# A change to a kernel

A Trainium2 kernel in raw Bass. Each change is traced through the code before it is run; then its result is given, and at the end why.

## The inputs

From the reference program:

~~~python
D_MODEL = 1024
BATCH = 1
SEQ = 2048
DEPTH = 1
CHUNK = 64
PLE_DIM = 256
CONV_DIM = 512
CONV_WIDTH = 31
N_HEADS = 8
N_KV_HEADS = 2
HEAD_DIM = 64
ATTN_DIM = N_HEADS * HEAD_DIM
KV_DIM = N_KV_HEADS * HEAD_DIM
GROUP = N_HEADS // N_KV_HEADS
WINDOW = 128
WINDOW_CHUNKS = WINDOW // CHUNK
ROPE_THETA = 10000.0
D_FF = 2816
FFN_CONV_WIDTH = 3
N_BRANCHES = 2
EPS = 1e-6
IN_DIM = 2 * CONV_DIM + ATTN_DIM + 2 * KV_DIM + N_BRANCHES * D_MODEL
kernel_name = "hybrid_conformer_swa_sink_gated_block"
_drawn_inputs = setup_inputs
def setup_inputs(seed: int = 0) -> dict:
    key = jax.random.key(seed)
    ks = jax.random.split(key, 24)
    L, D = DEPTH, D_MODEL
    gain = lambda k, n: 1.0 + _normal(k, (L, n), 0.05)
    return {
        "x": _normal(ks[0], (BATCH, SEQ, D), 1.0),
        "p": _normal(ks[1], (DEPTH, BATCH, SEQ, PLE_DIM), 1.0),
        "positions": (jnp.arange(SEQ, dtype=jnp.int32)[None, :]
                      + jax.random.randint(ks[2], (BATCH, 1), 0, 1024, dtype=jnp.int32)),
        "g_pre_mix": gain(ks[3], D),
        "w_in": _normal(ks[4], (L, D, IN_DIM), D ** -0.5),
        "conv_dw_w": _normal(ks[5], (L, CONV_WIDTH, CONV_DIM), CONV_WIDTH ** -0.5),
        "conv_dw_b": _normal(ks[6], (L, CONV_DIM), 0.02),
        "conv_ln_g": gain(ks[7], CONV_DIM),
        "conv_ln_b": _normal(ks[8], (L, CONV_DIM), 0.02),
        "w_conv_out": _normal(ks[9], (L, CONV_DIM, D), CONV_DIM ** -0.5),
        "attn_sinks": _normal(ks[10], (L, N_HEADS), 1.0),
        "w_attn_out": _normal(ks[11], (L, ATTN_DIM, D), ATTN_DIM ** -0.5),
        "w_out": _normal(ks[12], (L, D, D), D ** -0.5),
        "g_post_mix": gain(ks[13], D),
        "g_pre_ffn": gain(ks[14], D),
        "w_up": _normal(ks[15], (L, D, 2 * D_FF), D ** -0.5),
        "ffn_dw_w": _normal(ks[16], (L, FFN_CONV_WIDTH, D_FF), FFN_CONV_WIDTH ** -0.5),
        "ffn_dw_b": _normal(ks[17], (L, D_FF), 0.02),
        "w_down": _normal(ks[18], (L, D_FF, D), D_FF ** -0.5),
        "g_post_ffn": gain(ks[19], D),
        "w_ple": _normal(ks[20], (L, PLE_DIM, D), PLE_DIM ** -0.5),
        "w_ple_gate": _normal(ks[21], (L, D, D), D ** -0.5),
    }
def setup_inputs(seed=0):
    import zlib
    import numpy as np
    out = dict(_drawn_inputs(seed))
    spreads = {}
    factors = {'conv_ln_b': 3.695, 'attn_sinks': 8.0, 'ffn_dw_b': 5.066}
    for name, (base, spread) in spreads.items():
        noise = np.random.default_rng([zlib.crc32(name.encode()), seed]).standard_normal(out[name].shape)
        drawn = base * np.exp(spread * noise) if base else spread * noise
        out[name] = __import__('jax').numpy.asarray(drawn.astype(out[name].dtype))
    for name, factor in factors.items():
        out[name] = (out[name] * factor).astype(out[name].dtype)
    return out
~~~

## The kernel

This version passes the check below. Parts that the changes do not touch are left out, as marked.

~~~python
from contextlib import ExitStack
import numpy as np
import concourse.bass as bass
from concourse import mybir
F32 = mybir.dt.float32
F32R = mybir.dt.float32r
I32 = mybir.dt.int32
ALU = mybir.AluOpType
ACT = mybir.ActivationFunctionType
AX = mybir.AxisListType
ds = bass.ds
P = 128
# ... lines 13 to 25 left out
CH = 64
# ... lines 27 to 29 left out
FB = (0, 8, 16, NF)
# ... lines 31 to 33 left out
EPS = 1e-6
SCALE = HD ** -0.5
SLOTS = 3
B_GLU = 0
B_QKV = B_GLU + 2 * NC
B_GA = B_QKV + PAIRS + 2
B_MRG = B_GA + KD_
B_WO = B_MRG + 2 * KD_
B_UP = [0, 0, 0]
B_DN = [0, 0, 0]
_at = B_WO + KD_
for _q in range(3):
    _n = FB[_q + 1] - FB[_q]
    B_UP[_q], B_DN[_q] = _at, _at + 2 * _n
    _at += 2 * _n + _n * KD_ // 8
B_WP = _at
B_PG = B_WP + NP * KD_ // 8
NB = B_PG + KD_
assert NB == 122
GB_BLOCK = [B_MRG + i for i in (0, 1, 3, 5, 8, 9, 12, 13)]
AT_BLOCK = [B_MRG + i for i in (2, 6, 10, 14)]
CV_BLOCK = [B_MRG + i for i in (4, 7, 11, 15)]
FIRST_MERGE = [b for i in range(4) for b in (GB_BLOCK[2 * i], GB_BLOCK[2 * i + 1], AT_BLOCK[i])] + CV_BLOCK
def block_order():
    order = [(0, b) for b in range(B_GLU, B_GA)]
    for c in range(CHUNKS):
        order += [(c, b) for b in range(B_GA, B_MRG)]
        order += [(c, b) for b in (FIRST_MERGE if c == 0 else range(B_MRG, B_WO))]
        order += [(c, b) for b in range(B_WO, B_UP[0])]
        if c + 1 == CHUNKS:
            order.append((c, B_WP))
        if c + 1 < CHUNKS:
            order += [(c + 1, b) for b in range(B_GLU, B_QKV)]
        for q in range(3):
            ahead = 2 if q < 2 else 0
            order += [(c, b) for b in range(B_UP[q] + (2 if q else 0), B_DN[q])]
            order += [(c, B_DN[q] + FN + b) for b in range(ahead)]
            if c + 1 < CHUNKS and q == 2:
                order.append((c + 1, B_QKV))
            order += [(c, b) for b in range(B_DN[q], B_UP[q + 1] if q < 2 else B_WP)]
        if c + 1 < CHUNKS:
            order += [(c + 1, b) for b in range(B_QKV + 1, B_GA)]
        order += [(c, b) for b in range(B_WP + (c + 1 == CHUNKS), NB)]
    return order
ORDER = block_order()
PLACE = {cb: n for n, cb in enumerate(ORDER)}
FRESH = []
LOADED = []
STORED = []
_seen, _loads, _stores = set(), [0] * SLOTS, [0] * SLOTS
_count = 0
for _n, (_c, _b) in enumerate(ORDER):
    _fresh = _b not in _seen
# ... lines 87 to 94 stand in the diff
COLS = {}
def _col(name, n):
    COLS[name] = sum(w for _, w in COLS.values()), n
for _name, _n in (("g_pre_mix", KD_), ("conv_w", NC * TAPS), ("conv_b", NC), ("ln_g", NC), ("ln_b", NC),
                  ("g_post_mix", KD_), ("g_pre_ffn", KD_), ("ffn_w", NF * 3), ("ffn_b", NF), ("g_post_ffn", KD_),
                  ("sinks", 2 * PAIRS), ("inv_freq", 1), ("sin_sign", 1), ("eps", 1)):
    _col(_name, _n)
NCOL = sum(w for _, w in COLS.values())
X, LN, POST, PRE, PF = range(5)
def norm_order():
    order = [(X, 0), (LN, 0)]
    for c in range(CHUNKS):
        if c + 1 < CHUNKS:
            order.append((X, c + 1))
        order += [(POST, c), (PRE, c)]
        if c + 1 < CHUNKS:
            order.append((LN, c + 1))
        order.append((PF, c))
    return order
SUM_AT = {key: n for n, key in enumerate(norm_order())}
def summed_in_parts(key):
    return key[1] > (key[0] == X) if key[0] in (X, LN) else key[1] + 1 < CHUNKS
PART_AT = {key: n for n, key in enumerate(key for key in norm_order() if summed_in_parts(key))}
LAST_DIRECT = (X, 0), (POST, CHUNKS - 1), (PF, CHUNKS - 1)
SQ_AT = {}
_count = 0
for _key in SUM_AT:
    SQ_AT[_key] = _count
    _count += NC if _key[0] == LN else KD_
TWO_PI = 2 * np.pi
C1 = 6.28125
C2 = float(np.floor((TWO_PI - C1) * 2 ** 20) / 2 ** 20)
C3 = float(np.float32(TWO_PI - C1 - C2))
MAGIC = 1.5 * 2 ** 23
PI_IN = 3.1415925
def build_kernel(nc, x, p, positions, weights, columns, identity, split_weights, out):
    with ExitStack() as ctx:
        top = [(nc.sbuf_base + 63) // 64 * 64]
        def region(nbytes):
            at = top[0]
            top[0] += (nbytes + 63) // 64 * 64
            assert top[0] <= nc.sbuf_usable_end, top[0]
            return at
        def sb(name, shape, dt, at=None):
# ... lines 139 to 148 stand in the diff
        ca_hi = sb("ca_hi", [P, KD_, T], F32R, at)
        ca_lo = sb("ca_lo", [P, KD_, T], F32R, at + 16 * K)
        f_hi = sb("f_hi", [P, FN, T], F32R, at)
        f_lo = sb("f_lo", [P, FN, T], F32R, at + 16 * K)
        ple_first = sb("ple_first", [P, 6, T], F32, at + 16 * K)
        ple_rest = sb("ple_rest", [P, 2, T], F32, at + 8 * K)
        at = region(32 * K)
        y_hi = sb("y_hi", [P, KD_, T], F32R, at)
        y_lo = sb("y_lo", [P, KD_, T], F32R, at + 16 * K)
        h = sb("h", [P, KD_, T], F32)
        at = region(16 * K)
        gate_a = sb("gate_a", [P, KD_, T], F32, at)
        acc = sb("acc", [P, KD_, T], F32, at)
        at = region(4 * (NC * (HALO + T) + NC * T))
        conv_in = sb("conv_in", [P, NC, HALO + T], F32, at)
        conv_acc = sb("conv_acc", [P, NC, T], F32, at + 4 * NC * (HALO + T))
        x_in = sb("x_in", [P, KD_, T], F32, at)
        ple_last = sb("ple_last", [P, KD_, T], F32, at)
        conv_halo = sb("conv_halo", [P, NC, HALO], F32)
        ffn_halo = sb("ffn_halo", [P, NF, 2], F32)
        ffn_edge = sb("ffn_edge", [P, NF, 2], F32)
        ffn_et = sb("ffn_et", [P, NF], F32)
        kT = sb("kT", [P, CH + T], F32)
        v_odd = sb("v_odd", [P, TT, P], F32)
        v_even = sb("v_even", [P, TT + 1, P], F32)
        at = region(2 * K)
        v_feat = sb("v_feat", [P, T], F32, at)
        r_last = sb("r_last", [P, T], F32, at)
        at = region(8 * K)
        q_block = sb("q_block", [P, SUB, PAIRS, CH], F32, at)
        g_conv = sb("g_conv", [P, 2, T], F32, at)
        g_act = sb("g_act", [P, 2, T], F32, at + 4 * K)
        gate_b = sb("gate_b", [P, 2, T], F32, at)
        part_a = sb("part_a", [P, 2, T], F32, at + 4 * K)
        at = region(4 * K)
        sin_t = sb("sin_t", [P, T], F32, at)
        cos_t = sb("cos_t", [P, T], F32, at + 2 * K)
        trig = sb("trig", [P, 2, T], F32, at)
        at = region(4 * K)
        rope_a = sb("rope_a", [P, 2, T], F32, at)
        f_tmp = sb("f_tmp", [P, 2, T], F32, at)
        prob = sb("prob", [P, 2, PAIRS, P], F32, at)
        part_b = sb("part_b", [P, 2, T], F32, at)
        glu_sg = sb("glu_sg", [P, 2, T], F32, at)
        ple_sg = sb("ple_sg", [P, 2, T], F32, at)
        at = region(4 * K)
        rope_b = sb("rope_b", [P, 2, T], F32, at)
        probT = sb("probT", [P, 2, PAIRS, P], F32, at)
        y_tmp = sb("y_tmp", [P, 2, T], F32, at)
        ple_t = sb("ple_t", [P, 2, T], F32, at)
        at = region(6 * K)
        angle = sb("angle", [P, T], F32, at)
        turns = sb("turns", [P, T], F32, at + 2 * K)
        pos_i = sb("pos_i", [P, T], I32, at + 4 * K)
        at = region(4 * K)
# ... lines 204 to 208 left out
        at = region(2 * K)
# ... lines 210 to 220 left out
        at = region(32 * 7)
# ... lines 222 to 228 left out
        ps = ctx.enter_context(nc.psum_tensor("ps", [P, 8, T], F32))
# ... lines 230 to 243 left out
        def column(name, i=0):
            first, n = COLS[name]
            return col[:, first + i:first + i + 1]
        def column_range(name):
            first, n = COLS[name]
            return col[:, first:first + n]
# ... lines 250 to 253 left out
        def sum_bank(kind, c):
            return BC if kind != X else 6 if c == 1 else XS
# ... lines 256 to 267 left out
            return AT_BANK if c == 0 and i % 2 else CV_BANK
        def ple_bank(c, j):
            return ((1, 6) if c + 1 < CHUNKS else (6, 4))[j % 2]
        def ple_tile(c, j):
            return ple_last[:, j] if c + 1 == CHUNKS else ple_first[:, j] if j < 6 else ple_rest[:, j - 6]
        def dn_done(q, j):
            return B_DN[q] + ((FB[q + 1] - FB[q]) * (j + 1) - 1) // 8
        def up_done(t, half):
            return up_block(1) + 1 if t < 2 else up_block(t) + half
        ident_loaded = sem("ident_loaded")
        const_loaded, xh_loaded, pos_loaded, p_loaded, out_stored = map(
            sem, ("const_loaded", "xh_loaded", "pos_loaded", "p_loaded", "out_stored"))
        x_loaded = [sem(f"x_loaded_{t}") for t in range(TT)]
        w_loaded = [sem(f"w_loaded_{i}") for i in range(SLOTS)]
        w_stored = [sem(f"w_stored_{i}") for i in range(SLOTS)]
        setup = sem("setup")
        block_done = sem("block_done")
        w_hi_ready = sem("w_hi_ready")
        w_lo_ready = sem("w_lo_ready")
        u_scaled, u_hi_ready, u_lo_ready = map(sem, ("u_scaled", "u_hi_ready", "u_lo_ready"))
        row_root, row_square, row_step, bc_ready, s_hi_ready, s_lo_ready = map(
            sem, ("row_root", "row_square", "row_step", "bc_ready", "s_hi_ready", "s_lo_ready"))
        sq_ready, ss_added, ss_zeroed, ssum_done = map(sem, ("sq_ready", "ss_added", "ss_zeroed", "ssum_done"))
        trig_step, trig_ready, trig_done = map(sem, ("trig_step", "trig_ready", "trig_done"))
        glu_sig, glu_done, halo_in, halo_out, conv_tap = map(sem, ("glu_sig", "glu_done", "halo_in", "halo_out", "conv_tap"))
        rope_swapped, rope_step, rope_done, k_halo, v_out, vt_done, v_step, v_ready = map(
            sem, ("rope_swapped", "rope_step", "rope_done", "k_halo", "v_out", "vt_done", "v_step", "v_ready"))
        qk_done, sm_step, sm_ready, exp_done, pn_step, pn_ready, t_done, pt_ready, \
            pv_done, ao_hi, ao_lo, gate_a_ready = map(sem, (
                "qk_done", "sm_step", "sm_ready", "exp_done", "pn_step", "pn_ready",
                "t_done", "pt_ready", "pv_done", "ao_hi", "ao_lo", "gate_a_ready"))
        ln_summed, mean_ready, ln_centred, ln_scaled, silu_ready, c_hi, c_lo = map(
            sem, ("ln_summed", "mean_ready", "ln_centred", "ln_scaled", "silu_ready", "c_hi", "c_lo"))
        gate_b_ready, part_a_ready, merged, yt_ready, y_hi_ready, y_lo_ready, y2_out = map(
            sem, ("gate_b_ready", "part_a_ready", "merged", "yt_ready", "y_hi_ready", "y_lo_ready", "y2_out"))
        mid_step, h_mid, u2_ready, u2_hi, u2_lo = map(sem, ("mid_step", "h_mid", "u2_ready", "u2_hi", "u2_lo"))
        r_ready, gate_scaled, val_scaled = map(sem, ("r_ready", "gate_scaled", "val_scaled"))
        halo_kept, edge_step, edge_ready, tap0_ready, tap1_done, conv3_done, gelu_ready, ft_ready, f_hi_ready, f_lo_ready = map(
            sem, ("halo_kept", "edge_step", "edge_ready", "tap0_ready", "tap1_done", "conv3_done", "gelu_ready", "ft_ready",
                  "f_hi_ready", "f_lo_ready"))
        dn_first, dn_acc, dn_tile, p_hi, p_lo = map(
            sem, ("dn_first", "dn_acc", "dn_tile", "p_hi", "p_lo"))
        h3_step, h3_mid, h3_hi, h3_lo, ple_done, ple_out, ple_sig, ple_mul, out_ready = map(
            sem, ("h3_step", "h3_mid", "h3_hi", "h3_lo", "ple_done", "ple_out", "ple_sig", "ple_mul", "out_ready"))
        SETUPS = 7
        ones_rounded = sem("ones_rounded")
        block = ctx.enter_context(nc.Block())
        @block.sync
        def _(sp):
            sp.dma_start(col[:, :], columns).then_inc(const_loaded, 16)
            def load_x(c, k):
                sp.dma_start(x_in[:, 2 * k:2 * k + 2], x[c, :, 2 * k:2 * k + 2]).then_inc(x_loaded[k], 16)
            def load_h(c, k):
# ... lines 321 to 326 stand in the diff
                if n >= SLOTS:
                    sp.wait_ge(block_done, n - SLOTS + 1)
# ... lines 329 to 348 stand in the diff
            for n in range(len(ORDER)):
                c, b = ORDER[n]
                if n >= SLOTS and FRESH[n - (SLOTS - 1)]:
                    store_block(n - (SLOTS - 1))
                rows_with = (AT_BLOCK[3], CV_BLOCK[0], CV_BLOCK[1], CV_BLOCK[2]) if c == 0 else range(B_MRG + 9, B_MRG + 9 + TT)
                if c + 1 < CHUNKS and b in rows_with:
                    sp.wait_ge(silu_ready, (c + 1) * NC)
                    load_x(c + 1, rows_with.index(b))
                if 0 <= n - PLACE[0, B_WO + KD_ - 1] < TT:
                    sp.wait_ge(y_lo_ready, KD_)
                    load_h(0, n - PLACE[0, B_WO + KD_ - 1])
                if c and 0 <= b - (B_MRG + 2) < TT:
                    sp.wait_ge(out_stored, c * 16 * KD_)
                    load_h(c, b - (B_MRG + 2))
                if c + 1 == CHUNKS and b == B_WO:
                    sp.wait_ge(c_lo, CHUNKS * NC)
                    sp.dma_start(p_feat[:, :, :], p[c]).then_inc(p_loaded, 16)
                if b == B_UP[0] + SLOTS + 3:
                    sp.wait_ge(u2_lo, c * KD_ + KD_)
                    sp.dma_start(p_feat[:, :, :], p[c]).then_inc(p_loaded, 16)
                    if c + 1 < CHUNKS:
                        load_positions(c + 1)
                load_block(n)
                if n == SLOTS - 1:
                    sp.dma_start(ident[:, :], identity).then_inc(ident_loaded, 16)
                    store_block(0)
        @block.gpsimd
        def _(pool):
            for n in range(len(ORDER)):
# ... lines 378 to 388 stand in the diff
            copy = nc.scalar.activation
            act.wait_ge(const_loaded, 16)
            act.wait_ge(setup, SETUPS)
            def done(c, b):
                act.wait_ge(block_done, PLACE[c, b] + 1)
            def square(kind, c, j, src, slot):
                q = SQ_AT[kind, c] + j
                act.wait_ge(ss_added, q + 1)
                copy(sq[:, slot], src, ACT.Square).then_inc(sq_ready, 1)
            def sum_round(kind, c):
                act.wait_ge(ss_added, SQ_AT[kind, c] + (NC if kind == LN else KD_) + 2)
                copy(s_hi[:, :], ssum[:, :], ACT.Copy).then_inc(s_hi_ready, 1)
            def sum_root(kind, c, count):
                if summed_in_parts((kind, c)) and kind != LN:
                    sum_round(kind, c)
                act.wait_ge(ssum_done, SUM_AT[kind, c] + 1)
                copy(r_row[:, :], ps[:, sum_bank(kind, c)], ACT.Abs_reciprocal_sqrt, bias=column("eps"),
                     scale=1.0 / count).then_inc(row_root, 1)
                act.wait_ge(row_root, SUM_AT[kind, c] + 1)
                copy(sq[:, 0], r_row[:, :], ACT.Square).then_inc(row_square, 1)
            def x_squares(c, first, end):
                for j in range(first, end):
                    act.wait_ge(x_loaded[j // 2], (c + 1) * 16)
                    square(X, c, j, x_in[:, j], j % 2)
            def x_norm(c):
                x_squares(c, 0, KD_)
                sum_root(X, c, D)
            def u_tile(c, f):
                if c and f == 0:
                    done(c - 1, GB_BLOCK[KD_ - 1])
                act.wait_ge(u_scaled, c * KD_ + f + 1)
                copy(u_hi[:, f], u_tmp[:, f % 2], ACT.Copy).then_inc(u_hi_ready, 1)
            def glu_gate(c, j):
                done(c, B_GLU + 2 * j + 1)
                if j >= 2:
                    act.wait_ge(glu_done, c * NC + j - 1)
                copy(glu_sg[:, j % 2], ps[:, GLU_BANK[j][1]], ACT.Sigmoid).then_inc(glu_sig, 1)
            def sines(c):
                act.wait_ge(trig_ready, c * 2 + 1)
                copy(sin_t[:, :], trig[:, 0], ACT.Sin, scale=column("sin_sign")).then_inc(trig_done, 1)
                act.wait_ge(trig_ready, c * 2 + 2)
                copy(cos_t[:, :], trig[:, 1], ACT.Sin).then_inc(trig_done, 1)
            def rope_swap(c, j):
                done(c, B_QKV + j)
                if j >= 2:
                    act.wait_ge(rope_done, c * (PAIRS + 1) + j - 1)
                for q in range(4):
                    last = copy(rope_b[32 * q:32 * q + 32, j % 2], ps[32 * (q ^ 1):32 * (q ^ 1) + 32, qk_bank(c, j)],
                                ACT.Copy)
                last.then_inc(rope_swapped, 1)
            def value_out(c):
                done(c, B_QKV + PAIRS + 1)
                copy(v_feat[:, :], ps[:, V_BANK], ACT.Copy).then_inc(v_out, 1)
# ... lines 442 to 487 left out
            def centred_squares(c, first, end):
                for j in range(first, end):
                    act.wait_ge(ln_centred, c * NC + j + 1)
                    square(LN, c, j, conv_acc[:, j], j % 2)
            def silu(c, first, end):
                for j in range(first, end):
# ... lines 494 to 661 left out
                        warm_root()
                    act.wait_ge(dn_acc, c * 2 * KD_ + KD_ + j + 1)
                    square(PF, c, j, acc[:, j], j % 2)
                sum_root(PF, c, D)
                if more:
                    rope_swap(c + 1, 0)
                    rope_swap(c + 1, 1)
                    h3_tile(c, 0)
                    for j in range(1, PAIRS - 1):
                        h3_tile(c, 2 * j - 1)
                        h3_tile(c, 2 * j)
                        rope_swap(c + 1, j + 1)
                    rope_swap(c + 1, PAIRS)
                    h3_tile(c, 5)
                    ple_evict(c, 0)
                    ple_evict(c, 1)
                    h3_tile(c, 6)
                    ple_evict(c, 2)
                    ple_evict(c, 3)
                    value_out(c + 1)
                    for j in range(4, KD_):
                        ple_evict(c, j)
                    h3_tile(c, 7)
                    value_rows(c + 1)
                else:
                    for j in range(4, 7):
                        ple_evict(c, j)
                    for j in range(KD_):
                        h3_tile(c, j)
                        if j == 0:
                            ple_evict(c, 7)
                for j in range(4):
                    ple_gate(c, j)
                if more:
                    silu(c + 1, 0, NC)
                for j in range(4, KD_):
                    ple_gate(c, j)
                    if j == 4:
                        store(c, 0)
                    store(c, j - 3)
            for f in range(5, KD_):
                store(CHUNKS - 1, f)
            act.wait_ge(out_stored, CHUNKS * 16 * KD_)
        @block.tensor
        def _(pe):
            pe.wait_ge(const_loaded, 16)
            pe.wait_ge(setup, SETUPS)
            def ready(c, b):
                n = PLACE[c, b]
                if FRESH[n]:
                    pe.wait_ge(w_lo_ready, FRESH[n])
                else:
# ... lines 714 to 730 stand in the diff
                    for k in range(8):
                        if k == 4 and between is not None:
                            between()
                        by_rounded(ps[:, bank], c, b, k, hi[:, k], lo[:, k], k == 0)
                    ready(c, b)
                    for k in range(8):
                        last = by_remainder(ps[:, bank], c, b, k, hi[:, k], k == 7)
                    last.then_inc(block_done, 1)
                    return
                ready(c, b)
                for k in range(8):
                    if k == 4 and between is not None:
                        between()
                    last = product(ps[:, bank], c, b, k, hi[:, k], lo[:, k], k == 0, k == 7)
                last.then_inc(block_done, 1)
            def by_tile(c, b, banks, hi, lo, hi_there, lo_there, count, between=None):
                n = len(banks)
                if FRESH[PLACE[c, b]]:
                    for i in range(n):
                        if 2 * i == n and between is not None:
                            between()
                        ks = range(i * 8 // n, (i + 1) * 8 // n)
                        rounded_there(c, b + i)
                        for k in ks:
                            first = k * n % 8
# ... lines 756 to 765 stand in the diff
                                last = by_remainder(ps[:, banks[o]], c, b + i, k * n % 8 + o, hi[:, k], k == 7)
                        last.then_inc(block_done, 1)
                    return
                for k in range(8):
                    if k == 4 and between is not None:
                        between()
                    if k % (8 // n) == 0:
                        ready(c, b + k * n // 8)
# ... lines 774 to 784 stand in the diff
            def warm_up(n):
                for _ in range(n):
                    nc.tensor.matmul(ps[:, BC], ones[:, :], v_even[:, 0:TT].rearrange("p t n -> p (t n)"), start=True, stop=True)
            def token_sums(kind, c):
                bank = ps[:, sum_bank(kind, c)]
                if summed_in_parts((kind, c)):
                    pe.wait_ge(ones_rounded, 1)
                    pe.wait_ge(s_hi_ready, PART_AT[kind, c] + 1)
                    nc.tensor.matmul(bank, ones_r[:, :], s_hi[:, :], start=True, stop=False)
                    pe.wait_ge(s_lo_ready, PART_AT[kind, c] + 1)
                    nc.tensor.matmul(bank, ones_r[:, :], s_lo[:, :], start=False, stop=True).then_inc(ssum_done, 1)
                else:
                    pe.wait_ge(ss_added, SQ_AT[kind, c] + (NC if kind == LN else KD_) + 2)
                    nc.tensor.matmul(bank, ones[:, :], ssum[:, :], start=True, stop=True).then_inc(ssum_done, 1)
            def sums_but_last(kind, c):
                pe.wait_ge(y2_out, c * KD_ + 4)
                pe.wait_ge(ss_added, SQ_AT[kind, c] + KD_ - 1 + 2)
                nc.tensor.matmul(ps[:, BC], ones[:, :], ssum[:, :], start=True, stop=False)
            def sums_of_last(kind, c):
                pe.wait_ge(sq_ready, SQ_AT[kind, c] + KD_)
                nc.tensor.matmul(ps[:, BC], ones[:, :], sq[:, (KD_ - 1) % 2], start=False, stop=True).then_inc(ssum_done, 1)
            def glu_pair(c, j, between=None):
                if j == 2:
                    pe.wait_ge(glu_done, c * NC + 1)
                by_tile(c, B_GLU + 2 * j, GLU_BANK[j], u_hi, u_lo, u_hi_ready, u_lo_ready, c * KD_, between)
            def queries_keys(c):
                for j in range(PAIRS + 1):
                    if c == 0:
                        pe.wait_ge(glu_done, (2, 2, 3, 3, 4)[j])
                    full_block(c, B_QKV + j, qk_bank(c, j), u_hi, u_lo)
                full_block(c, B_QKV + PAIRS + 1, V_BANK, u_hi, u_lo)
            def value_rows(c):
                if c == 0:
                    pe.wait_ge(ident_loaded, 16)
                pe.wait_ge(v_out, c + 1)
                for t in range(TT):
                    last = nc.tensor.transpose(ps[:, V_BANK, P * t:P * t + P], v_feat[:, P * t:P * t + P], ident[:, :])
                last.then_inc(vt_done, 1)
            def scores(c, i):
                pe.wait_ge(rope_done, (c + 1) * (PAIRS + 1))
                if c and i == 0:
                    pe.wait_ge(ple_sig, c * KD_ - 4)
                for s in range(2):
                    for b in range(2):
                        for g in range(2):
                            rows = ds(CH * g, CH)
                            if s == 0:
                                keys = kT[rows, ds(2 * CH * i, 2 * CH)].rearrange("p (h k) -> p h k", h=2)[:, ::-1]
                            else:
                                keys = kT[rows, ds(2 * CH * i + CH, 2 * CH)]
                            last = nc.tensor.matmul(ps[:, SC + g, ds(2 * P * s + P * b, P)],
                                                    q_block[rows, 2 * i + s, 2 * b:2 * b + 2].rearrange("p a t -> p (a t)"), keys, start=True, stop=True)
                last.then_inc(qk_done, 1)
# ... lines 838 to 900 left out
            def conv_outs(c, i):
# ... lines 902 to 914 left out
                for k in range(NC):
                    pe.wait_ge(c_lo, c * NC + k + 1)
                    for n in range(2):
                        bank = ps[:, cv_bank(c, i)[n]]
                        if c:
                            last = product(bank, c, b, 2 * k + n, ca_hi[:, k], ca_lo[:, k], k == 0, k == NC - 1)
                        else:
                            by_rounded(bank, c, b, 2 * k + n, ca_hi[:, k], ca_lo[:, k], k == 0)
# ... lines 923 to 996 left out
            def ple_tiles(c, first, end, between=None):
                for j in range(first, end):
# ... lines 999 to 1002 left out
                    for k in range(NP):
                        last = product(ps[:, ple_bank(c, j)], c, B_WP + j // 4, (NP * j + k) % 8, f_hi[:, FN - NP + k],
                                       f_lo[:, FN - NP + k], k == 0, k == NP - 1)
                        if j == first and k == 0 and between is not None:
# ... lines 1007 to 1133 left out
        def _(dve):
# ... lines 1135 to 1146 left out
            def done(c, b):
                dve.wait_ge(block_done, PLACE[c, b] + 1)
            def sum_rest(kind, c):
                dve.wait_ge(s_hi_ready, PART_AT[kind, c] + 1)
                V.tensor_tensor(s_lo[:, :], ssum[:, :], s_hi[:, :].bitcast(F32), ALU.subtract).then_inc(s_lo_ready, 1)
            def token_norm(kind, c, count):
                at = SUM_AT[kind, c]
                if summed_in_parts((kind, c)) and kind != LN:
                    sum_rest(kind, c)
                dve.wait_ge(ssum_done, at + 1)
                if (kind, c) in LAST_DIRECT:
                    dve.sem_inc(ss_added, 1)
                dve.wait_ge(row_root, at + 1)
                V.tensor_scalar(ssum[:, :], ps[:, sum_bank(kind, c)], -0.5 / count, -0.5 * EPS, ALU.mult, ALU.add).then_inc(row_step, 1)
# ... lines 1161 to 1164 left out
                V.scalar_tensor_tensor(r_row[:, :] if kind == X else ps[:, BC], ssum[:, :], 1.5, r_row[:, :],
# ... lines 1166 to 1169 left out
            def add_square(kind, c, j):
                q = SQ_AT[kind, c] + j
                dve.wait_ge(ss_zeroed, SUM_AT[kind, c] + 1)
# ... lines 1173 to 1175 left out
            def x_adds(c, first, end):
                for j in range(first, end):
# ... lines 1178 to 1185 left out
            def u_rest(c, f):
                dve.wait_ge(u_hi_ready, c * KD_ + f + 1)
                V.tensor_tensor(u_lo[:, f], u_tmp[:, f % 2], u_hi[:, f].bitcast(F32), ALU.subtract).then_inc(u_lo_ready, 1)
# ... lines 1189 to 1223 left out
            def tap(j):
# ... lines 1225 to 1228 left out
                first, last, bank = next((f, l, b) for f, (l, b) in zip((0,) + tuple(r[0] + 1 for r in runs), runs) if t <= l)
                dst = ps[:, bank] if t < last else conv_acc[:, j]
                old = ps[:, bank] if t > first else conv_acc[:, j]
# ... lines 1232 to 1236 left out
                else:
                    dve.wait_ge(conv_tap, max(last_tap[j], last_tap[j - 2]) if j >= 2 and t == first else last_tap[j])
# ... lines 1239 to 1290 left out
            def score_maxima(c, i):
                scores = ps[:, SC:SC + 2].rearrange("p g (n k) -> p (g n) k", k=P)
                dve.wait_ge(qk_done, c * SUB // 2 + i + 1)
                if c == 0 and i == 0:
                    for g in range(2):
                        first = scores[:, 4 * g:4 * g + 2, CH:]
                        last = V.tensor_tensor(first, first, prev_bias[:, :].unsqueeze(1).broadcast_to([P, 2, CH]), ALU.add)
# ... lines 1298 to 1300 left out
                V.tensor_tensor(s_sink[:, :], column_range("sinks"), s_m[:, :], ALU.subtract)
                V.tensor_scalar(s_neg[:, :], s_m[:, :], -1.0, None, ALU.mult).then_inc(sm_ready, 1)
            def attend(c, i):
# ... lines 1304 to 1319 left out
                for s in range(2):
# ... lines 1321 to 1323 left out
                    V.tensor_tensor(ca_lo[:, NC:, now], ao, ca_hi[:, NC:, now].bitcast(F32), ALU.subtract).then_inc(ao_lo, 1)
# ... lines 1325 to 1345 left out
            def ln_rest(c, first, end):
                for j in range(first, end):
                    dve.wait_ge(c_hi, c * NC + j + 1)
                    V.tensor_tensor(ca_lo[:, j], silu_c[:, j % 2], ca_hi[:, j].bitcast(F32),
                                    ALU.subtract).then_inc(c_lo, 1)
            def merge(c, i):
                done(c, CV_BLOCK[i])
                done(c, AT_BLOCK[i])
                for n in range(2):
# ... lines 1355 to 1364 left out
                    V.tensor_tensor(y_lo[:, 2 * i + n], y_tmp[:, n], y_hi[:, 2 * i + n].bitcast(F32),
                                    ALU.subtract).then_inc(y_lo_ready, 1)
# ... lines 1367 to 1371 left out
            def merge_conv(i):
                done(0, CV_BLOCK[i])
                for n in range(2):
# ... lines 1375 to 1383 left out
                    V.tensor_tensor(y_lo[:, 2 * i + n], y_tmp[:, n], y_hi[:, 2 * i + n].bitcast(F32),
                                    ALU.subtract).then_inc(y_lo_ready, 1)
# ... lines 1386 to 1396 left out
            def u2_rest(c, j):
                dve.wait_ge(u2_hi, c * KD_ + j + 1)
                V.tensor_tensor(y_lo[:, j], u2_tmp[:, j % 2], y_hi[:, j].bitcast(F32), ALU.subtract).then_inc(u2_lo, 1)
# ... lines 1400 to 1413 left out
            def h_rest(c, j):
                dve.wait_ge(u2_hi, c * KD_ + j + 1)
                V.scalar_tensor_tensor(y_lo[:, j], h[:, j], column("g_pre_ffn", j), y_hi[:, j].bitcast(F32),
                                       ALU.mult, ALU.subtract).then_inc(u2_lo, 1)
# ... lines 1418 to 1441 left out
            def up_rest(c, t, among=0):
                dve.wait_ge(f_hi_ready, c * NF + t + 1)
                V.tensor_tensor(f_lo[:, t % 8], f_tmp[:, t % 2], f_hi[:, t % 8].bitcast(F32),
                                ALU.subtract).then_inc(f_lo_ready, 1)
                taps(among)
            def p_rest(count):
                for k in range(NP):
                    dve.wait_ge(p_hi, count + k + 1)
                    V.tensor_tensor(f_lo[:, FN - NP + k], p_feat[:, k],
                                    f_hi[:, FN - NP + k].bitcast(F32), ALU.subtract).then_inc(p_lo, 1)
# ... lines 1452 to 1467 left out
            def h3_rest(c, j):
                dve.wait_ge(h3_hi, c * KD_ + j + 1)
                V.tensor_tensor(y_lo[:, j], h[:, j], y_hi[:, j].bitcast(F32), ALU.subtract).then_inc(h3_lo, 1)
# ... lines 1471 to 1679 left out
def weight_stream(w_in, w_conv_out, w_attn_out, w_out, w_up, w_down, w_ple, w_ple_gate):
# ... lines 1681 to 1694 left out
    first = 2 * NC
    heads = across_groups(w_in[:, first * P:(first + PAIRS) * P], 1)
    for j in range(PAIRS):
        column_of(heads, j)
    for j in range(PAIRS, PAIRS + 2):
        column_of(w_in, first + j)
    first += PAIRS + 2
    for j in range(KD_):
        column_of(w_in, first + j)
    merged = [None] * (2 * KD_)
    for j in range(KD_):
        merged[GB_BLOCK[j] - B_MRG] = _tiles(w_in, range(8), [first + KD_ + j] * 8)
# ... lines 1707 to 1713 left out
        column_of(w_out, j)
    for q in range(3):
        ts = range(FB[q], FB[q + 1])
        if q == 0:
            by_tile(w_up, (0, NF, 1, NF + 1))
            ts = range(2, FB[1])
        pairs(w_up, ts, NF)
        for j in range(KD_):
            column_of(w_down, j, list(range(FB[q], FB[q + 1])))
    for j in range(KD_):
        column_of(w_ple, j)
    by_tile(w_ple_gate, range(4))
    for j in range(4, KD_):
        column_of(w_ple_gate, j)
    stream = np.stack(tiles).reshape(NB, 8, P, P)
    return np.ascontiguousarray(stream.transpose(0, 2, 1, 3)).reshape(NB, P, 8 * P)
def column_array(g_pre_mix, conv_dw_w, conv_dw_b, conv_ln_g, conv_ln_b, g_post_mix, g_pre_ffn, ffn_dw_w, ffn_dw_b,
                 g_post_ffn, attn_sinks):
    def cols(v):
        return v.reshape(-1, P).T
    def taps(w):
        return w.T.reshape(-1, P, w.shape[0]).transpose(1, 0, 2).reshape(P, -1)
    half = HD // 2
    inv_freq = (10000.0 ** (-np.arange(half) / half)).astype(np.float32)
    sign = np.where(np.arange(P) % HD < half, -1.0, 1.0).astype(np.float32)
    parts = {
        "g_pre_mix": cols(g_pre_mix), "conv_w": taps(conv_dw_w), "conv_b": cols(conv_dw_b), "ln_g": cols(conv_ln_g),
        "ln_b": cols(conv_ln_b), "g_post_mix": cols(g_post_mix), "g_pre_ffn": cols(g_pre_ffn), "ffn_w": taps(ffn_dw_w),
        "ffn_b": cols(ffn_dw_b), "g_post_ffn": cols(g_post_ffn),
        "sinks": np.repeat(np.repeat(attn_sinks.reshape(2, 1, 2, 2), 2, axis=1).reshape(8, 2).T, CH, axis=0),
        "inv_freq": np.tile(inv_freq, P // half)[:, None], "sin_sign": sign[:, None],
        "eps": np.full((P, 1), EPS, np.float32),
    }
    return np.ascontiguousarray(np.concatenate([parts[n] for n in COLS], axis=1))
def by_chunk(rows):
    return np.ascontiguousarray(rows.reshape(CHUNKS, T, -1, P).transpose(0, 3, 2, 1))
def kernel(x, p, positions, g_pre_mix, w_in, conv_dw_w, conv_dw_b, conv_ln_g, conv_ln_b, w_conv_out, attn_sinks,
           w_attn_out, w_out, g_post_mix, g_pre_ffn, w_up, ffn_dw_w, ffn_dw_b, w_down, g_post_ffn, w_ple, w_ple_gate):
    import concourse.bacc as bacc
    from concourse.bass_utils import run_bass_kernel_spmd
    n = {k: np.asarray(v) for k, v in locals().items() if k not in ("bacc", "run_bass_kernel_spmd")}
    arrays = {
        "x": by_chunk(n["x"][0]),
        "p": by_chunk(n["p"][0, 0]),
        "positions": np.ascontiguousarray(n["positions"]),
        "weights": weight_stream(*(n[k][0] for k in ("w_in", "w_conv_out", "w_attn_out", "w_out", "w_up", "w_down",
                                                     "w_ple", "w_ple_gate"))),
        "columns": column_array(*(n[k][0] for k in ("g_pre_mix", "conv_dw_w", "conv_dw_b", "conv_ln_g", "conv_ln_b",
                                                    "g_post_mix", "g_pre_ffn", "ffn_dw_w", "ffn_dw_b", "g_post_ffn",
                                                    "attn_sinks"))),
        "identity": np.eye(P, dtype=np.float32),
    }
# ... lines 1766 to 1772 stand in the diff
    return got.results[0]["out_h"].reshape(CHUNKS, P, KD_, T).transpose(0, 3, 2, 1).reshape(1, SEQ, D)
~~~

## The check

Each version is built for the chip and then run in the instruction-level simulator with its race detector on. The run must end, and the outputs must be finite and agree with the reference within bounds. A version can fail by a data race, a semaphore race, a deadlock, NaN or inf, wrong values, a read of memory that it has not written, or a refusal by the build. The simulator fills memory that was never written with NaN and refuses most reads of bytes that still belong to an earlier tile. The race detector takes semaphore waits and drains, with what follows from them, as order. Queue order serves between TensorE's matmuls and transposes, except in the row-tile case below; on another engine it does not order a compute instruction's write after an earlier compute instruction's read, whatever the distance. It also counts as data races, when nothing orders them, two engines on one PSUM bank and 32-partition quadrant, reads included; two matmuls from different row tiles of one tiling mode into one bank and quadrant; and two Pool instructions in which different Q7 cores both read or both write the same 16 partitions, the cores being counted from each operand's start partition. A wait on an engine's compute instruction covers its earlier compute instructions. Most reads of SBUF or PSUM bytes last written under another tensor's name are refused, padding included.

## Change 1, to the kernel above

~~~diff
--- before.py
+++ after.py
@@ -87,8 +87,8 @@
     _seen.add(_b)
     _count += _fresh
     FRESH.append(_count if _fresh else 0)
-    _loads[_n % SLOTS] += 16 if _fresh else 32
-    _stores[_n % SLOTS] += 32 if _fresh else 0
+    _loads[_n % SLOTS] += 16
+    _stores[_n % SLOTS] += 16 if _fresh else 0
     LOADED.append(_loads[_n % SLOTS])
     STORED.append(_stores[_n % SLOTS])
 assert len(ORDER) == NB * CHUNKS and _count == NB
@@ -139,10 +139,9 @@
             n = 4 * int(np.prod(shape[1:]))
             return nc.alloc_sbuf_tensor_at(name, shape, dt, offset=region(n) if at is None else at)
         K = 1024
-        w_hi = sb("w_hi", [P, SLOTS, 8, P], F32R)
-        at = region(SLOTS * 4 * K)
-        w_lo = sb("w_lo", [P, SLOTS, 8, P], F32R, at)
-        w_stage = sb("w_stage", [P, SLOTS, 8, P], F32, at)
+        at = region(SLOTS * 8 * K)
+        w_pair = sb("w_pair", [P, 2 * SLOTS, 8, P], F32R, at)
+        w_stage = sb("w_stage", [P, 2 * SLOTS - 1, 8, P], F32, at + 4 * K)
         u_hi = sb("u_hi", [P, KD_, T], F32R)
         u_lo = sb("u_lo", [P, KD_, T], F32R)
         at = region(32 * K)
@@ -321,6 +320,8 @@
                 sp.dma_start(h[:, 2 * k:2 * k + 2], x[c, :, 2 * k:2 * k + 2]).then_inc(xh_loaded, 16)
             def load_positions(c):
                 sp.dma_start(pos_i[:, :], positions[0:1, ds(c * T, T)].broadcast_to([P, T])).then_inc(pos_loaded, 16)
+            def both(slot):
+                return w_pair[:, 2 * slot:2 * slot + 2].bitcast(F32).rearrange("p i k n -> p (i k n)")
             def load_block(n):
                 b = ORDER[n][1]
                 slot = n % SLOTS
@@ -329,20 +330,14 @@
                     if FRESH[n - SLOTS]:
                         sp.wait_ge(w_stored[slot], STORED[n - SLOTS])
                 if FRESH[n]:
-                    sp.dma_start(w_stage[:, slot].rearrange("p k n -> p (k n)"), weights[b]).then_inc(w_loaded[slot], 16)
-                else:
-                    sp.dma_start(w_hi[:, slot].bitcast(F32).rearrange("p k n -> p (k n)"),
-                                 split_weights[b, 0]).then_inc(w_loaded[slot], 16)
-                    sp.dma_start(w_lo[:, slot].bitcast(F32).rearrange("p k n -> p (k n)"),
-                                 split_weights[b, 1]).then_inc(w_loaded[slot], 16)
+                    sp.dma_start(w_stage[:, 2 * slot].rearrange("p k n -> p (k n)"), weights[b]).then_inc(w_loaded[slot], 16)
+                else:
+                    sp.dma_start(both(slot), split_weights[b]).then_inc(w_loaded[slot], 16)
             def store_block(n):
                 b = ORDER[n][1]
                 slot = n % SLOTS
                 sp.wait_ge(w_lo_ready, FRESH[n])
-                sp.dma_start(split_weights[b, 0],
-                             w_hi[:, slot].bitcast(F32).rearrange("p k n -> p (k n)")).then_inc(w_stored[slot], 16)
-                sp.dma_start(split_weights[b, 1],
-                             w_lo[:, slot].bitcast(F32).rearrange("p k n -> p (k n)")).then_inc(w_stored[slot], 16)
+                sp.dma_start(split_weights[b], both(slot)).then_inc(w_stored[slot], 16)
             load_positions(0)
             for t in range(TT):
                 load_x(0, t)
@@ -378,11 +373,11 @@
                 if FRESH[n]:
                     slot = n % SLOTS
                     pool.wait_ge(w_loaded[slot], LOADED[n])
-                    nc.gpsimd.tensor_copy(w_hi[:, slot], w_stage[:, slot]).then_inc(w_hi_ready, 1)
+                    nc.gpsimd.tensor_copy(w_pair[:, 2 * slot], w_stage[:, 2 * slot]).then_inc(w_hi_ready, 1)
                     pool.wait_ge(w_hi_ready, FRESH[n])
                     for k in range(0, 8, 2):
-                        last = nc.gpsimd.tensor_tensor(w_lo[:, slot, k:k + 2], w_stage[:, slot, k:k + 2],
-                                                       w_hi[:, slot, k:k + 2].bitcast(F32), ALU.subtract)
+                        last = nc.gpsimd.tensor_tensor(w_pair[:, 2 * slot + 1, k:k + 2], w_stage[:, 2 * slot, k:k + 2],
+                                                       w_pair[:, 2 * slot, k:k + 2].bitcast(F32), ALU.subtract)
                     last.then_inc(w_lo_ready, 1)
         @block.scalar
         def _(act):
@@ -714,17 +709,17 @@
                     pe.wait_ge(w_loaded[n % SLOTS], LOADED[n])
             def product(bank, c, b, kk, hi, lo, start, stop):
                 slot = PLACE[c, b] % SLOTS
-                nc.tensor.matmul(bank, w_hi[:, slot, kk], hi, start=start, stop=False)
-                nc.tensor.matmul(bank, w_hi[:, slot, kk], lo, start=False, stop=False)
-                return nc.tensor.matmul(bank, w_lo[:, slot, kk], hi, start=False, stop=stop)
+                nc.tensor.matmul(bank, w_pair[:, 2 * slot, kk], hi, start=start, stop=False)
+                nc.tensor.matmul(bank, w_pair[:, 2 * slot, kk], lo, start=False, stop=False)
+                return nc.tensor.matmul(bank, w_pair[:, 2 * slot + 1, kk], hi, start=False, stop=stop)
             def rounded_there(c, b):
                 pe.wait_ge(w_hi_ready, FRESH[PLACE[c, b]])
             def by_rounded(bank, c, b, kk, hi, lo, start):
                 slot = PLACE[c, b] % SLOTS
-                nc.tensor.matmul(bank, w_hi[:, slot, kk], hi, start=start, stop=False)
-                nc.tensor.matmul(bank, w_hi[:, slot, kk], lo, start=False, stop=False)
+                nc.tensor.matmul(bank, w_pair[:, 2 * slot, kk], hi, start=start, stop=False)
+                nc.tensor.matmul(bank, w_pair[:, 2 * slot, kk], lo, start=False, stop=False)
             def by_remainder(bank, c, b, kk, hi, stop):
-                return nc.tensor.matmul(bank, w_lo[:, PLACE[c, b] % SLOTS, kk], hi, start=False, stop=stop)
+                return nc.tensor.matmul(bank, w_pair[:, PLACE[c, b] % SLOTS * 2 + 1, kk], hi, start=False, stop=stop)
             def full_block(c, b, bank, hi, lo, between=None):
                 if FRESH[PLACE[c, b]]:
                     rounded_there(c, b)
@@ -756,10 +751,10 @@
                             slot = PLACE[c, b + i] % SLOTS
                             pe.wait_ge(hi_there, count + k + 1)
                             for o in range(n):
-                                nc.tensor.matmul(ps[:, banks[o]], w_hi[:, slot, first + o], hi[:, k], start=(k == 0), stop=False)
+                                nc.tensor.matmul(ps[:, banks[o]], w_pair[:, 2 * slot, first + o], hi[:, k], start=(k == 0), stop=False)
                             pe.wait_ge(lo_there, count + k + 1)
                             for o in range(n):
-                                nc.tensor.matmul(ps[:, banks[o]], w_hi[:, slot, first + o], lo[:, k], start=False, stop=False)
+                                nc.tensor.matmul(ps[:, banks[o]], w_pair[:, 2 * slot, first + o], lo[:, k], start=False, stop=False)
                         ready(c, b + i)
                         for k in ks:
                             for o in range(n):
@@ -774,11 +769,11 @@
                     slot, first = PLACE[c, b + k * n // 8] % SLOTS, k * n % 8
                     pe.wait_ge(hi_there, count + k + 1)
                     for o in range(n):
-                        nc.tensor.matmul(ps[:, banks[o]], w_hi[:, slot, first + o], hi[:, k], start=(k == 0), stop=False)
-                        nc.tensor.matmul(ps[:, banks[o]], w_lo[:, slot, first + o], hi[:, k], start=False, stop=False)
+                        nc.tensor.matmul(ps[:, banks[o]], w_pair[:, 2 * slot, first + o], hi[:, k], start=(k == 0), stop=False)
+                        nc.tensor.matmul(ps[:, banks[o]], w_pair[:, 2 * slot + 1, first + o], hi[:, k], start=False, stop=False)
                     pe.wait_ge(lo_there, count + k + 1)
                     for o in range(n):
-                        last = nc.tensor.matmul(ps[:, banks[o]], w_hi[:, slot, first + o], lo[:, k], start=False,
+                        last = nc.tensor.matmul(ps[:, banks[o]], w_pair[:, 2 * slot, first + o], lo[:, k], start=False,
                                                 stop=(k == 7))
                     if (k + 1) * n % 8 == 0:
                         last.then_inc(block_done, 1)
@@ -1766,7 +1761,7 @@
     nc = bacc.Bacc("TRN2", target_bir_lowering=False, num_devices=1, dynamic_dma_scratch_size=1024)
     args = {k: nc.dram_tensor(f"in_{k}", a.shape, mybir.dt.from_np(a.dtype), kind="ExternalInput").ap()
             for k, a in arrays.items()}
-    split_weights = nc.dram_tensor("split_weights", (NB, 2, P, 8 * P), F32, kind="Internal").ap()
+    split_weights = nc.dram_tensor("split_weights", (NB, P, 2 * 8 * P), F32, kind="Internal").ap()
     out = nc.dram_tensor("out_h", (CHUNKS, P, KD_, T), F32, kind="ExternalOutput").ap()
     build_kernel(nc, split_weights=split_weights, out=out, **args)
     got = run_bass_kernel_spmd(nc, [{f"in_{k}": a for k, a in arrays.items()}], core_ids=[0])
~~~

### Trace

1. The diff, hunk by hunk:
   - Counters: `_loads` rises 16 per load, `_stores` 16 per fresh store.
   - Allocation: one region of `SLOTS * 8 * K` holds `w_pair` [P, 6, 8, P] F32R; `w_stage` [P, 5, 8, P] F32 starts 4 KiB in. `w_hi` and `w_lo` disappear.
   - Sync helper: `both(slot)` is a flat F32 view of two neighbouring `w_pair` entries.
   - Sync loads and stores: fresh goes to `w_stage[:, 2 * slot]`, non-fresh is one DMA instead of two, and a store is one DMA instead of two.
   - Pool: the copy and four subtractions are re-indexed.
   - PE: `product`, `by_rounded`, `by_remainder` and both branches of `by_tile` are re-indexed.
   - DRAM: `split_weights` becomes (NB, P, 2048).

2. Addresses. An entry is 8·128·4 = 4096 bytes. `w_pair[:, i]` is at `at + 4096·i`. `w_stage[:, i]` is at `at + 4096 + 4096·i`. Slot 0: rounded part at +0, remainder (entry 1) at +4096, stage entry 0 at +4096. Slot 1: rounded +8192, remainder +12288, stage entry 2 at 4096+8192 = 12288. Slot 2: rounded +16384, remainder +20480, stage entry 4 at 4096+16384 = 20480. Each stage entry coincides exactly with the remainder of its slot. The stage tensor ends at 4096+5·4096 = 24576, which is the region size, so index 4 is in bounds and nothing spills into `u_hi`.

3. Space. Before: `w_hi` 12 KiB plus a 12 KiB region. After: 24 KiB. All are multiples of 64, so every later address is unchanged.

4. Do the flat views build? `w_pair[:, 2 * slot:2 * slot + 2]` has free strides 1024, 128, 1 with counts 2, 8, 128, so `p (i k n)` merges into 2048 contiguous elements. `split_weights[b]` is [128, 2048] F32. Shapes and dtypes agree; no cast takes place, so issuing from SP is legal. The partition dimension leads on both sides with 128, and each row is 8 KiB: few descriptors, far under 65,535 per engine. The contents match too: the store writes rounded then remainder for each partition, and the load reads back the same order.

5. Semaphore sums. Take the first trips, all fresh: n = 0, 1, 2 load slots 0, 1, 2, with LOADED 16 each. n = 3 goes to slot 0 with LOADED 32. One DMA adds 16 each time, so the Pool's `wait_ge(w_loaded[slot], LOADED[n])` needs that load and all earlier ones. For a non-fresh block in the middle, such as (1, B_GLU) inside chunk 0, LOADED rises by 16 and the load posts 16. `ready` waits for the exact sum.

6. Could two DMAs be in flight on one `w_loaded` semaphore, so that partial counts mix? The load of n waits `block_done >= n - SLOTS + 1`. Block n-3 was finished by a PE that had waited for `w_lo_ready` (Pool had waited for the load) or `w_loaded` itself. So at most one load per slot is open. The split of one pair over two DMAs on one semaphore is gone, which leaves fewer partial counts than before.

7. Stores. `store_block(0)` comes after load 2, posts 16, and STORED[0] is 16. At n = 3, `store_block(1)` is issued, then load 3 waits `w_stored[0] >= 16`. At n = 4, store 2, then load 4 waits `w_stored[1] >= 16`. A non-fresh entry leaves `_stores` alone and is guarded by `if FRESH[n - SLOTS]`. A second store for a slot is issued only after load n+3, which waited for the first. The last trip, in the last chunk, has neither fresh block nor store. No wait asks for more than is posted, so no hang comes from the change of 32 to 16.

8. The store of block n must precede the load of `split_weights[b]` in a later chunk. The Trainium skill's DMA page states that a shared queue does not order them; only the completion count does. Every fresh block n has load n+3 after it, and that load waits for STORED[n] on SP itself. Reuse lies further away than three blocks: B_GLU of chunk 1 comes long after the same block of chunk 0. The read of DRAM is therefore ordered and initialised. The shape change gives all 122 blocks full coverage by their stores.

9. Pool. `tensor_copy(w_pair[:, 2 * slot], w_stage[:, 2 * slot])`: destination +8192·slot, source +4096+8192·slot, disjoint. Is the rounded entry still being read? Its former readers are Pool's own subtractions (closed by `w_lo_ready`, which SP waits for before the store), the PE (closed by `block_done`) and the store DMA (closed by `w_stored`); all were awaited by SP before the load whose count the Pool waits for.

10. The subtraction writes `w_pair[:, 2 * slot + 1, k:k + 2]` over the same bytes it reads as `w_stage[:, 2 * slot, k:k + 2]`, element on element in ascending order. The earlier copy's read and write of these entries are closed by `pool.wait_ge(w_hi_ready, FRESH[n])`. The four pieces touch distinct 1 KiB ranges: k = 0 covers bytes 0 to 1023, k = 6 covers 3072 to 4095. All operands begin at partition 0, so each Q7 core stays on its own 16 partitions. Pool touches no PSUM.

11. Names under which bytes are read. Fresh: DMA writes `w_stage`, Pool reads `w_stage`. Piece k = 2 has not been overwritten when piece k = 0 is written, so its read still finds `w_stage` bytes. After k = 6 the whole remainder entry belongs to `w_pair`. The rounded entry was written as `w_pair`. Does `both(slot)` read anything else? No: the store waits `w_lo_ready >= FRESH[n]`, raised by the last piece, and the earlier pieces are on the same Pool engine, which that wait covers. Non-fresh: the DMA writes both entries as `w_pair`, and the PE reads the same name. Entries 1 and 3 of `w_stage` overlap the rounded parts of slots 1 and 2 but no printed line accesses them.

12. PE indices. `by_rounded` uses entry 2·slot after `rounded_there`, and the Pool writes only entry 2·slot+1 meanwhile, so matmuls that start early do not meet the subtraction. `PLACE[c, b] % SLOTS * 2 + 1` evaluates left to right: place 5 gives 2·2+1 = 5. `by_remainder` runs after `ready`. In the non-fresh branch of `by_tile`, rounded, remainder, rounded are used in the former order with `start=(k == 0)` and `stop=(k == 7)` unchanged. Operands remain F32R [128, 128].

13. An early store beside PE reads: both only read. The PE lines left out (838 to 900, 902 to 914, 923 to 996) cannot be checked for old names; the printed `conv_outs` and `ple_tiles` go through the helpers.

14. Weighing. Layout, sums, names and order all close. The riskiest new access is the single store and reload through `both(slot)`, beside the shifted alias `w_stage`; `sp.wait_ge(w_lo_ready, FRESH[n])` before the store and `sp.wait_ge(w_stored[slot], STORED[n - SLOTS])` before reuse close it. The forecast is that the version passes.

Verdict before the run: it passes the check (chance of passing: 95 in 100).

### Result

The version passed the check. It also gave the right result on a Trainium2 chip.

## Why change 1 passed

A near version read memory that it had not written, or went out of bounds:

~~~text
RuntimeError: Attempt to read data for sbuf tensor w_hi_49 (id: 6) accessed memory that's potentially conflicting with
  - w_lo_50 (line 140, 
~~~

From that version to this one (the hunks that bear on the fault; one other is left out):

~~~diff
--- before.py
+++ after.py
@@ -141,6 +141,5 @@
         K = 1024
         at = region(SLOTS * 8 * K)
-        w_hi = sb("w_hi", [P, 2 * SLOTS, 8, P], F32R, at)
-        w_lo = sb("w_lo", [P, 2 * SLOTS - 1, 8, P], F32R, at + 4 * K)
+        w_pair = sb("w_pair", [P, 2 * SLOTS, 8, P], F32R, at)
         w_stage = sb("w_stage", [P, 2 * SLOTS - 1, 8, P], F32, at + 4 * K)
         u_hi = sb("u_hi", [P, KD_, T], F32R)
@@ -322,6 +321,6 @@
             def load_positions(c):
                 sp.dma_start(pos_i[:, :], positions[0:1, ds(c * T, T)].broadcast_to([P, T])).then_inc(pos_loaded, 16)
-            def w_pair(slot):
-                return w_hi[:, 2 * slot:2 * slot + 2].bitcast(F32).rearrange("p i k n -> p (i k n)")
+            def both(slot):
+                return w_pair[:, 2 * slot:2 * slot + 2].bitcast(F32).rearrange("p i k n -> p (i k n)")
             def load_block(n):
                 b = ORDER[n][1]
@@ -334,10 +333,10 @@
                     sp.dma_start(w_stage[:, 2 * slot].rearrange("p k n -> p (k n)"), weights[b]).then_inc(w_loaded[slot], 16)
                 else:
-                    sp.dma_start(w_pair(slot), split_weights[b]).then_inc(w_loaded[slot], 16)
+                    sp.dma_start(both(slot), split_weights[b]).then_inc(w_loaded[slot], 16)
             def store_block(n):
                 b = ORDER[n][1]
                 slot = n % SLOTS
                 sp.wait_ge(w_lo_ready, FRESH[n])
-                sp.dma_start(split_weights[b], w_pair(slot)).then_inc(w_stored[slot], 16)
+                sp.dma_start(split_weights[b], both(slot)).then_inc(w_stored[slot], 16)
             load_positions(0)
             for t in range(TT):
@@ -375,9 +374,9 @@
                     slot = n % SLOTS
                     pool.wait_ge(w_loaded[slot], LOADED[n])
-                    nc.gpsimd.tensor_copy(w_hi[:, 2 * slot], w_stage[:, 2 * slot]).then_inc(w_hi_ready, 1)
+                    nc.gpsimd.tensor_copy(w_pair[:, 2 * slot], w_stage[:, 2 * slot]).then_inc(w_hi_ready, 1)
                     pool.wait_ge(w_hi_ready, FRESH[n])
                     for k in range(0, 8, 2):
-                        last = nc.gpsimd.tensor_tensor(w_lo[:, 2 * slot, k:k + 2], w_stage[:, 2 * slot, k:k + 2],
-                                                       w_hi[:, 2 * slot, k:k + 2].bitcast(F32), ALU.subtract)
+                        last = nc.gpsimd.tensor_tensor(w_pair[:, 2 * slot + 1, k:k + 2], w_stage[:, 2 * slot, k:k + 2],
+                                                       w_pair[:, 2 * slot, k:k + 2].bitcast(F32), ALU.subtract)
                     last.then_inc(w_lo_ready, 1)
         @block.scalar
@@ -711,15 +710,15 @@
             def product(bank, c, b, kk, hi, lo, start, stop):
                 slot = PLACE[c, b] % SLOTS
-                nc.tensor.matmul(bank, w_hi[:, 2 * slot, kk], hi, start=start, stop=False)
-                nc.tensor.matmul(bank, w_hi[:, 2 * slot, kk], lo, start=False, stop=False)
-                return nc.tensor.matmul(bank, w_lo[:, 2 * slot, kk], hi, start=False, stop=stop)
+                nc.tensor.matmul(bank, w_pair[:, 2 * slot, kk], hi, start=start, stop=False)
+                nc.tensor.matmul(bank, w_pair[:, 2 * slot, kk], lo, start=False, stop=False)
+                return nc.tensor.matmul(bank, w_pair[:, 2 * slot + 1, kk], hi, start=False, stop=stop)
             def rounded_there(c, b):
                 pe.wait_ge(w_hi_ready, FRESH[PLACE[c, b]])
             def by_rounded(bank, c, b, kk, hi, lo, start):
                 slot = PLACE[c, b] % SLOTS
-                nc.tensor.matmul(bank, w_hi[:, 2 * slot, kk], hi, start=start, stop=False)
-                nc.tensor.matmul(bank, w_hi[:, 2 * slot, kk], lo, start=False, stop=False)
+                nc.tensor.matmul(bank, w_pair[:, 2 * slot, kk], hi, start=start, stop=False)
+                nc.tensor.matmul(bank, w_pair[:, 2 * slot, kk], lo, start=False, stop=False)
             def by_remainder(bank, c, b, kk, hi, stop):
-                return nc.tensor.matmul(bank, w_lo[:, PLACE[c, b] % SLOTS * 2, kk], hi, start=False, stop=stop)
+                return nc.tensor.matmul(bank, w_pair[:, PLACE[c, b] % SLOTS * 2 + 1, kk], hi, start=False, stop=stop)
             def full_block(c, b, bank, hi, lo, between=None):
                 if FRESH[PLACE[c, b]]:
@@ -771,9 +770,9 @@
                     pe.wait_ge(hi_there, count + k + 1)
                     for o in range(n):
-                        nc.tensor.matmul(ps[:, banks[o]], w_hi[:, 2 * slot, first + o], hi[:, k], start=(k == 0), stop=False)
-                        nc.tensor.matmul(ps[:, banks[o]], w_lo[:, 2 * slot, first + o], hi[:, k], start=False, stop=False)
+                        nc.tensor.matmul(ps[:, banks[o]], w_pair[:, 2 * slot, first + o], hi[:, k], start=(k == 0), stop=False)
+                        nc.tensor.matmul(ps[:, banks[o]], w_pair[:, 2 * slot + 1, first + o], hi[:, k], start=False, stop=False)
                     pe.wait_ge(lo_there, count + k + 1)
                     for o in range(n):
-                        last = nc.tensor.matmul(ps[:, banks[o]], w_hi[:, 2 * slot, first + o], lo[:, k], start=False,
+                        last = nc.tensor.matmul(ps[:, banks[o]], w_pair[:, 2 * slot, first + o], lo[:, k], start=False,
                                                 stop=(k == 7))
                     if (k + 1) * n % 8 == 0:
~~~

The riskiest place is the remainder half of each slot. The Pool engine writes it, one store DMA reads it together with the rounded half, and a later reload fills both for the PE. The rule comes from the check: most reads of bytes last written under another tensor's name are refused. Here `w_pair` is that one name. The Pool engine writes `w_pair[:, 2 * slot + 1, k:k + 2]`, `both(slot)` reads entries 2·slot and 2·slot+1 after `sp.wait_ge(w_lo_ready, FRESH[n])`, and the PE reads the same entries.

The near version wrote the same bytes as `w_lo[:, 2 * slot, k:k + 2]`, but its store read them through `w_hi[:, 2 * slot:2 * slot + 2]`. The message names a read of `w_hi` conflicting with `w_lo`. The reading instruction is not shown; it is likely the first store. PE reads of `w_lo` after a reload through `w_hi` would break the same rule (not run).

The alias `w_stage` remains. It is harmless because each 1 KiB piece is read as `w_stage` before the subtraction rewrites it as `w_pair`, and the next fresh load writes `w_stage` again before it is read.

The trace in hindsight. Step 11 decided it: it follows each half by name through the Pool engine, store, reload and PE. Steps 2, 5, 7 and 10 recount correctly: 24576 bytes, 16 per load and per store, four 1 KiB pieces. Step 12 has one false phrase, "Operands remain F32R [128, 128]": that holds for the weights, while the moving `hi[:, k]` is [128, T], with T = 512 if `ps` [P, 8, T] fills the eight 2 KiB banks. Nothing depends on it. Step 13 rested on left-out PE lines, and the result settles that they hold no broken use of the old names. Its list of them is incomplete: lines 999 to 1002 and the PE part of lines 1007 to 1133 are left out too.

To carry over. When two transfers are merged into one over neighbouring SBUF entries, check that every read of either half uses the tensor name under which its bytes were last written; a matching address is not enough for this checker.
